# A change to a kernel

A Trainium2 kernel in raw Bass. Each change is traced through the code before it is run; then its result is given, and at the end why.

## The inputs

From the reference program:

~~~python
D_MODEL = 2048
BATCH = 1
SEQ = 512
DEPTH = 1
CHUNK = 64
N_PREV_CHUNKS = 8
BAND = (N_PREV_CHUNKS + 1) * CHUNK
ATTN_HEADS = 8
ATTN_HEAD_DIM = 128
ATTN_WIDTH = ATTN_HEADS * ATTN_HEAD_DIM
REL_CLIP = 128
SSM_WIDTH = D_MODEL // 2
SSM_GROUP = 16
SSM_GROUPS = SSM_WIDTH // SSM_GROUP
SSM_STATE = 64
DT_MIN = 0.001
DT_MAX = 0.1
IN_SPLITS = (ATTN_WIDTH, 2 * ATTN_WIDTH, 3 * ATTN_WIDTH, 3 * ATTN_WIDTH + SSM_WIDTH,
             3 * ATTN_WIDTH + SSM_WIDTH + D_MODEL)
IN_WIDTH = 3 * ATTN_WIDTH + SSM_WIDTH + 2 * D_MODEL
PEER_HEADS = 8
PEER_NKEYS = 128
PEER_EXPERTS = PEER_NKEYS * PEER_NKEYS
PEER_HALF = 128
PEER_QDIM = 2 * PEER_HALF
PEER_TOPK = 16
PEER_BLOCK = 128
PLE_DIM = 256
LN_EPS = 1e-5
kernel_name = "hybrid_chunk_attn_s5_peer_deepnorm"
~~~

The reference program's inputs, by name, type and shape:

~~~text
x: float32 [1, 512, 2048]
p: float32 [1, 1, 512, 256]
ln_in_g: float32 [2048]
ln_in_b: float32 [2048]
w_in: float32 [1, 2048, 8192]
attn_rel_bias: float32 [1, 8, 257]
ssm_lam_re: float32 [1, 64, 64]
ssm_lam_im: float32 [1, 64, 64]
ssm_log_dt: float32 [1, 64]
ssm_b_re: float32 [1, 64, 64, 16]
ssm_b_im: float32 [1, 64, 64, 16]
ssm_c_re: float32 [1, 64, 16, 64]
ssm_c_im: float32 [1, 64, 16, 64]
ssm_d: float32 [1, 64, 16]
w_ssm_glu: float32 [1, 1024, 1024]
w_attn_up: float32 [1, 1024, 2048]
w_ssm_up: float32 [1, 1024, 2048]
w_mix_out: float32 [1, 2048, 2048]
ln1_g: float32 [1, 2048]
ln1_b: float32 [1, 2048]
w_peer_q: float32 [1, 2048, 2048]
peer_sub_keys: float32 [1, 8, 2, 128, 128]
peer_u: float32 [1, 16384, 2048]
peer_v: float32 [1, 16384, 2048]
ple_w_in: float32 [1, 256, 2048]
ple_norm_g: float32 [1, 2048]
ple_w_gate: float32 [1, 2048, 2048]
ln2_g: float32 [1, 2048]
ln2_b: float32 [1, 2048]
~~~

## The kernel

This version passes the check below. Parts that the changes do not touch are left out, as marked.

~~~python
import concourse.bass as bass
import numpy as np
from concourse import mybir
F32 = mybir.dt.float32
F32R = mybir.dt.float32r
U32 = mybir.dt.uint32
ALU = mybir.AluOpType
ACT = mybir.ActivationFunctionType
AX = mybir.AxisListType
P = 128
S = 512
D = 2048
TT = S // P
DC = D // P
HEADS, DH = 8, 128
W2 = 1024
WC = W2 // P
GROUPS, GCH, ST = 64, 16, 64
LC = 8
NC = S // LC
CB_G = 8
CB_Q = CB_G // 2
QN = GROUPS // 2
RH, NK, TOPK = 8, 128, 16
# ... lines 25 to 32 stand in the diff
PAIRS = SB // 2
LAST_ORDER = ((0, 0), (0, 1), (1, 0), (1, 1), (0, 2), (1, 2))
# ... lines 35 to 43 left out
SL = 2048
HALF = SL // 2
N_IN = 64
N_GLU = 4
N_UP = 16
N_OUT, N_Q, N_GATE = 16, 16, 16
N_U, N_V = 128, 128
AT_GLU = N_IN
AT_UP = AT_GLU + N_GLU
AT_OUT = AT_UP + N_UP
AT_Q = AT_OUT + N_OUT
AT_GATE = AT_Q + N_Q
AT_U = AT_GATE + N_GATE
AT_V = AT_U + N_U
N_SLABS = AT_V + N_V
BLK_GLU = N_IN + 1
BLK_UP = BLK_GLU + 2 * N_GLU
BLK_OUT = BLK_UP + 2 * N_UP
# ... lines 62 to 68 stand in the diff
ROUND = 1.5 * 2.0**23
PI_F32 = 3.1415925
# ... lines 71 to 82 left out
        last = eng.scalar_tensor_tensor(o_im, ta, -1.0, tb, ALU.mult, ALU.subtract)
    else:
        last = eng.tensor_tensor(o_im, ta, tb, ALU.add)
    eng.drain()
    return last
def build_trunk(nc, x, p_t, vecs, weights, band_ext, lam_re, lam_im, log_dt, b_in, c_in, d_skip,
                keys_t, ple_w, out):
    kb = 1024
    base = 1152
    ring_at, a_at = base, base + 48 * kb
    c_at = a_at + 64 * kb
    k_at = c_at + 32 * kb
    w_at = k_at + 2 * kb
    def sb(name, shape, at, dt=F32):
        return nc.alloc_sbuf_tensor_at(name, shape, dt, offset=int(at))
    def w(name, shape, at_kb, dt=F32):
        return sb(name, shape, w_at + at_kb * kb, dt)
    raw = [sb(f"raw{i}", [P, SL], ring_at + 8 * kb * i) for i in range(2)]
    whi = [sb(f"whi{i}", [P, SL], ring_at + 16 * kb + 8 * kb * i, F32R) for i in range(2)]
# ... lines 102 to 162 left out
    res = sb("res", [P, TT, D], a_at)
# ... lines 164 to 170 left out
    h1_hi = w("h1_hi", [P, DC, S], 0, F32R)
    h1_lo = w("h1_lo", [P, DC, S], 32, F32R)
# ... lines 173 to 178 left out
    mt = [w(f"mt{i}", [P, S], 70 + 2 * i) for i in range(2)]
# ... lines 180 to 210 left out
    act_in = [sb(f"act_in{k}", [P, 4, SD], a_at + (32 + 12 * k) * kb) for k in range(2)]
    gate_in = [sb(f"gate_in{k}", [P, 4, SD], a_at + (38 + 12 * k) * kb) for k in range(2)]
    ew_hi = [[sb(f"ew_hi0{k}", [P, 4, SD], c_at + 12 * k * kb, F32R) for k in range(2)],
             [w("ew_hi10", [P, 4, SD], 24, F32R), w("ew_hi11", [P, 4, SD], 54, F32R)]]
    ew_lo = [[sb(f"ew_lo0{k}", [P, 4, SD], c_at + (6 + 12 * k) * kb, F32R) for k in range(2)],
# ... lines 216 to 221 stand in the diff
    cell_f = w("cell_f", [P, PICKS], 67)
    cell_u = w("cell_u", [P, PICKS], 67.5, U32)
# ... lines 224 to 226 left out
    ln2_g = w("ln2_g", [P, D], 32)
    ln2_b = w("ln2_b", [P, D], 40)
    ps = [nc.alloc_psum_tensor(f"bank{i}", [P, S], F32) for i in range(8)]
    ps_p, ps_s, ps_t, ps_x, ps_y = ps[0:2], ps[2:4], ps[4:6], ps[6], ps[7]
    ps_pt = [ps_t[0], ps_t[1], ps_s[0], ps_s[1]]
# ... lines 232 to 237 stand in the diff
    act_d = dram("act_d", [SB, P, 4, SD])
    gates_d = dram("gates_d", [SB, 4, P, SD])
    act_last_d = dram("act_last_d", [EB, P, P])
    v_rows_d = dram("v_rows_d", [SB, 4, P, 4, 512])
    band_d = dram("band_d", [HEADS, P, 2 * P])
    y_d = dram("y_d", [P, CB_G, NC])
    sem = {}
    def sm(name):
        sem[name] = nc.alloc_semaphore(name)
        return sem[name]
    raw_landed = [sm("raw_landed0"), sm("raw_landed1")]
    hi_made, lo_made, blk_done, evac = sm("hi_made"), sm("lo_made"), sm("blk_done"), sm("evac")
# ... lines 250 to 258 left out
    turn_hi, turn_lo, h0_stored = sm("turn_hi"), sm("turn_lo"), sm("h0_stored")
# ... lines 260 to 263 left out
    k_zeroed, k_stored, toep_landed = sm("k_zeroed"), sm("k_stored"), sm("toep_landed")
# ... lines 265 to 269 left out
    g_stored = [sm("g_stored0"), sm("g_stored1")]
# ... lines 271 to 274 left out
    mt_turned, mt_used = sm("mt_turned"), sm("mt_used")
# ... lines 276 to 278 left out
    picks_made, exps_made, places_made = sm("picks_made"), sm("exps_made"), sm("places_made")
    zeros_made, zeros_laid = sm("zeros_made"), sm("zeros_laid")
    gate_placed = [sm(f"gate_placed{t}") for t in range(TD)]
    act_stored = [sm("act_stored0"), sm("act_stored1")]
# ... lines 283 to 285 left out
    branch_made = sm("branch_made")
    rows_laid, tables_made = sm("rows_laid"), sm("tables_made")
# ... lines 288 to 293 stand in the diff
    def wait_tile(engine, first, t):
        if t in POOL_TILES[first]:
            engine.wait_ge(pool_h_ready, pool_count(first) + POOL_TILES[first].index(t) + 1)
# ... lines 297 to 302 stand in the diff
            queue.dma_start(v_rows_d[bass.ds(sbn, 1), :, :, c, :].rearrange("a i p n -> p (a i) n"),
                            weights[bass.ds(AT_V + 4 * sbn + c, 1), :, :].rearrange("a p (i n) -> (a p) i n", i=4)
                            ).then_inc(rows_laid, 16)
        @block.sync
        def _(sp):
            def load_slab(n, slot):
                sp.wait_ge(lo_made, 2 * n + 1)
                sp.dma_start(raw[slot][:, :], weights[bass.ds(n, 1), :, :].rearrange("a p n -> (a p) n")
                             ).then_inc(raw_landed[slot], 16)
# ... lines 312 to 370 left out
            sp.wait_ge(merged, DC + 1)
# ... lines 372 to 388 left out
            with sp.Fori(AT_Q // 2 + 1, AT_GATE // 2 + 1) as j:
                for s in range(2):
                    load_slab(2 * j + s, s)
            sp.wait_ge(zeros_made, 1)
            with sp.Fori(0, N_GATE // 2) as j:
                for s in range(2):
                    load_slab(AT_GATE + 2 + 2 * j + s, s)
# ... lines 396 to 441 stand in the diff
                if second:
                    sp.wait_ge(ew_made, 8 * (J + 1) + 1)
# ... lines 444 to 452 left out
            for h in range(2):
                sp.wait_ge(act_stored[h], 32 * (EB // 2) + 16)
# ... lines 455 to 461 left out
            for nth, t in enumerate(LN2_ORDER):
                sp.wait_ge(h_ready, 2 * TT - pool_count(2) + nth + 1)
                sp.dma_start(out[t * P:(t + 1) * P, :], res[:, t, :]).then_inc(out_stored, 16)
# ... lines 465 to 467 left out
        def _(pool):
# ... lines 469 to 475 left out
                               pattern=[[-1, P]], channel_multiplier=1).then_inc(ident_made, 1)
            pool.sem_inc(lo_made, 3)
# ... lines 478 to 484 stand in the diff
                pool.drain()
                pool.tensor_tensor(out_, prm[:, 19, :], b, op1)
# ... lines 487 to 509 left out
            def low_part(j, slot):
                for half in range(2):
                    part = slice(half * HALF, (half + 1) * HALF)
                    pool.wait_ge(hi_made, 4 * j + 2 * slot + half + 1)
                    pool.tensor_tensor(wlo[slot][:, part], raw[slot][:, part],
                                       whi[slot][:, part].bitcast(F32), ALU.subtract).then_inc(lo_made, 1)
# ... lines 516 to 556 left out
            def low_parts(first, end):
                with pool.Fori(first, end) as j:
                    for slot in range(2):
                        low_part(j, slot)
            def biases(b, first):
                for n, t in enumerate(POOL_TILES[first]):
                    pool.wait_ge(gained, pool_count(first) + n + 1)
# ... lines 564 to 570 stand in the diff
            for k in range(PICKS):
                for t in range(TD):
# ... lines 573 to 580 left out
            def gather_acts(batch):
                for k in range(8 * batch, 8 * batch + 8):
                    pool.indirect_dma_start(out=act_p[:, k:k + 1], out_offset=None, in_=cells_d,
                                            in_offset=bass.IndirectOffsetOnAxis(ap=cell_u[:, k:k + 1], axis=0)
                                            ).then_inc(act_landed, 16)
            def gather_row(k):
                pool.indirect_dma_start(out=row[k % ROWS][:, :], out_offset=None, in_=experts_d,
                                        in_offset=bass.IndirectOffsetOnAxis(ap=expert_u[:, k:k + 1], axis=0)
# ... lines 589 to 594 stand in the diff
            gather_acts(0)
            for k in range(1, PICKS):
# ... lines 597 to 603 left out
        def _(act):
            copy = ACT.Copy
            def normalise(tiles, first, t, nth=None):
                act.wait_ge(rstd_ready, TT * first + (t if nth is None else nth) + 1)
                act.activation(tiles[:, t, :], tiles[:, t, :], ACT.Identity, bias=shift[:, t:t + 1],
                               scale=rstd[:, t:t + 1]).then_inc(xn_ready, 1)
            def std_of(first, t, nth=None):
                act.wait_ge(var_ready, TT * first + (t if nth is None else nth) + 1)
# ... lines 612 to 615 left out
            def turned_hi(dst, first):
                for t in range(TT):
                    for g in range(4):
                        act.wait_ge(turned, 16 * (first - 1) + 4 * t + g + 1)
                        act.activation(dst[:, 4 * g:4 * g + 4, t * P:(t + 1) * P],
                                       ps[4 * (t % 2) + g][:, :].rearrange("p (c t) -> p c t", c=4),
                                       copy).then_inc(turn_hi, 1)
# ... lines 623 to 628 left out
            def first_hi(slot, half):
                act.wait_ge(raw_landed[slot], 16)
                part = slice(half * HALF, (half + 1) * HALF)
# ... lines 632 to 653 left out
            def head(i, begins):
                def split_next(b):
                    nxt = b + 1
                    slot = nxt % 2
                    act.wait_ge(raw_landed[slot], 16 * (4 * i + nxt // 2 + 1))
                    act.wait_ge(blk_done, 8 * i + b + 1)
                    for half in range(2):
                        cols = slice(half * HALF, (half + 1) * HALF)
# ... lines 662 to 751 left out
            def next_hi(at, j, s, used_sem, used):
                slot = (s + 1) % 2
                act.wait_ge(raw_landed[slot], 16 * (at // 2 + j + 1 + s))
                act.wait_ge(used_sem, used)
                for half in range(2):
                    part = slice(half * HALF, (half + 1) * HALF)
# ... lines 758 to 786 left out
            for t in range(TT):
                act.dma_start(res[:, t, :], h0_d[t]).then_inc(res_landed, 16)
            def projections(at, blk0, o0, func, start=0, end=DC // 2, more=None):
                with act.Fori(start, end) as j:
                    for s in range(2):
                        o = 2 * j + s
                        next_hi(at, j, s, blk_done, blk0 + o)
                        act.wait_ge(blk_done, blk0 + o + 1)
                        act.wait_ge(mt_turned, o0 + o + 1)
                        act.activation(mt[s][:, :], ps_p[s][:, :], func).then_inc(evac, 1)
# ... lines 797 to 799 left out
            def embedding_out(q):
                t, c = q // 4, q % 4
                act.wait_ge(pw_done, q + 1)
                act.activation(emb[:, t, c * 512:(c + 1) * 512], ps[2 + q % 2][:, :], copy).then_inc(pw_evac, 1)
# ... lines 804 to 813 left out
            def squares(o):
                act.drain()
                act.activation(junk[:, :], emb[:, :, :].rearrange("p t d -> p (t d)")[:, bass.ds(o * 1024, 1024)],
                               ACT.Square, accum_out=sq_sum[:, bass.ds(o, 1)]).then_inc(sq_made, 1)
            projections(AT_Q, BLK_Q, N_OUT, copy, 0, DC // 4, squares)
            projections(AT_Q, BLK_Q, N_OUT, copy, DC // 4, DC // 2)
# ... lines 820 to 857 stand in the diff
                        act.activation(whi[slot][:, part], raw[slot][:, part], copy).then_inc(hi_made, 1)
                    if last:
                        continue
                    for b in ((0, 1) if m == 0 else (m + 1,) if m < 7 else ()):
                        act.wait_ge(ew_mul, 8 * J + b + 1)
                        act.activation(ew_hi[nxt][b // 4][:, b % 4, :], ew[:, b % 4, :], copy).then_inc(ew_hi_made, 1)
# ... lines 864 to 872 left out
        def _(pe):
            def block_of(bank, slot, n, rhs_hi, rhs_lo, chunk_ready=None, by_dve=None):
                if by_dve is not None:
                    pe.wait_ge(dve_lo_made, by_dve + 1)
                for half in range(2):
                    if by_dve is None:
                        pe.wait_ge(lo_made, 2 * n + half + 4)
                    for c in range(8 * half, 8 * half + 8):
                        cols = slice(c * P, (c + 1) * P)
                        if chunk_ready is not None:
                            chunk_ready(c)
                        pe.matmul(bank[:, :], whi[slot][:, cols], rhs_hi[:, c, :], start=c == 0, stop=False)
                        pe.matmul(bank[:, :], whi[slot][:, cols], rhs_lo[:, c, :], start=False, stop=False)
                        last = pe.matmul(bank[:, :], wlo[slot][:, cols], rhs_hi[:, c, :], start=False,
                                         stop=c == DC - 1)
                last.then_inc(blk_done, 1)
# ... lines 889 to 912 left out
            def first_block():
                for c in range(DC):
                    if c % 8 == 0:
                        pe.wait_ge(lo_made, c // 8 + 4)
                    cols = slice(c * P, (c + 1) * P)
# ... lines 918 to 1020 left out
            def two_blocks(n, slot, blk, rhs, pieces=False):
                for half in range(2):
# ... lines 1023 to 1026 left out
                    hi, lo = rhs[half]
                    for c in range(WC):
                        if pieces and c % 2 == 0:
                            pe.wait_ge(split_lo_made, c // 2 + 1)
                        part = slice(half * HALF + c * P, half * HALF + (c + 1) * P)
# ... lines 1032 to 1043 left out
            def projections(at, blk0, o0, rhs_hi, rhs_lo, second, chunk_ready=None):
# ... lines 1045 to 1047 left out
                def then(o, s):
                    pe.wait_ge(evac, blk0 + o - BLK_GLU + 3)
                    pe.wait_ge(mt_used, o0 + o + 1)
                    second(o, s).then_inc(mt_turned, 1)
# ... lines 1052 to 1072 left out
            for q in range(16):
# ... lines 1074 to 1076 left out
                for k in range(2):
                    last = pe.matmul(ps[2 + q % 2][:, :], p_sb[:, k, t * P:(t + 1) * P],
                                     pw_sb[:, k, c * 512:(c + 1) * 512], start=k == 0, stop=k == 1)
                last.then_inc(pw_done, 1)
            pe.wait_ge(pw_evac, 16)
# ... lines 1082 to 1096 stand in the diff
                    if c == 1:
                        pe.wait_ge(evac, BLK_V - BLK_GLU + 2)
                    in_turn = [(k, t) for k in range(2) for t in range(TD)]
# ... lines 1100 to 1106 stand in the diff
                        for b in range(4):
                            rows = slice(t * P, (t + 1) * P)
                            part = slice(b * 512, (b + 1) * 512)
                            pe.matmul(bank[:, :], hi[:, b, rows], whi[k][:, part], start=k == 0 and b == 0, stop=False)
# ... lines 1111 to 1120 left out
        def _(dve):
            def tt(o, a, b, op):
                return dve.tensor_tensor(o, a, b, op)
            def quarter(tiles, t, c):
                dve.bn_stats(stat[:, t, c, :], tiles[:, t, c * 512:(c + 1) * 512])
            def variance(t):
                dve.bn_aggr(mv[:, t, :], stat[:, t, :, :].rearrange("p a b -> p (a b)"))
                dve.drain()
                dve.tensor_scalar(std[:, t:t + 1], mv[:, t, 1:2], EPS, None, ALU.add).then_inc(var_ready, 1)
            def scale(first, t, nth=None):
                dve.wait_ge(std_ready, TT * first + (t if nth is None else nth) + 1)
# ... lines 1132 to 1135 left out
            def gain(tiles, g, first, t, nth=None):
                dve.wait_ge(xn_ready, TT * (first - 1) + (t if nth is None else nth) + 1)
# ... lines 1138 to 1163 left out
            def ts(o, a, s0, s1, op0, op1=None):
# ... lines 1165 to 1427 left out
            with dve.Fori(0, RH) as j:
# ... lines 1429 to 1451 left out
                at = bass.ds(j * TOPK, TOPK)
# ... lines 1453 to 1462 left out
            with dve.Fori(0, RH) as j:
                at, one, two = bass.ds(j * TOPK, TOPK), bass.ds(2 * j, 1), bass.ds(2 * j + 1, 1)
# ... lines 1465 to 1489 left out
            dve.wait_ge(zeros_laid, 16 * SB)
# ... lines 1491 to 1497 left out
            def weighted(p):
                return tt(ew[:, p % 4, :], act_in[p // 4][:, p % 4, :], gate_in[p // 4][:, p % 4, :], ALU.mult)
            def weighted_lo(nxt, p):
# ... lines 1501 to 1510 stand in the diff
                weighted(p)
                dve.drain()
# ... lines 1513 to 1529 stand in the diff
                tt(part, part, ps[4 * ((c + 1) % 2) + t][:, :], ALU.add).then_inc(v_added, 1)
            def pick_weights(J):
                dve.wait_ge(act_landed, 128 * (J + 1))
                at = slice(8 * J, 8 * J + 8) if isinstance(J, int) else bass.ds(8 * J, 8)
                tt(w_now[:, :], act_p[:, at], gate_p[:, at], ALU.mult)
            def add_pick(J, i):
                dve.drain()
                dve.wait_ge(row_landed[i % ROWS], 16 * (8 // ROWS * J + i // ROWS + 1))
                dve.scalar_tensor_tensor(res[:, TD, :], row[i % ROWS][:, :], w_now[:, i:i + 1], res[:, TD, :],
                                         ALU.mult, ALU.add).then_inc(row_used, 1)
# ... lines 1540 to 1571 left out
            J = PAIRS - 1
# ... lines 1573 to 1659 left out
~~~

## The check

Each version is built for the chip and then run in the instruction-level simulator with its race detector on. The run must end, and the outputs must be finite and agree with the reference within bounds. A version can fail by a data race, a semaphore race, a deadlock, NaN or inf, wrong values, a read of memory that it has not written, or a refusal by the build. The simulator fills memory that was never written with NaN and refuses most reads of bytes that still belong to an earlier tile.

## Change 1, to the kernel above

~~~diff
--- before.py
+++ after.py
@@ -25,8 +25,7 @@
 EB = NK
 SB = EB // 4
 GATES_AT = 2
-DVE_FROM = 12
-AUX_AT, EW_AT = 96, 108
+U_PLAIN, U_LATE = 16, 12
 TD = TT - 1
 SD = TD * P
 SB_EARLY = HEADS
@@ -62,7 +61,15 @@
 BLK_Q = BLK_OUT + N_OUT
 BLK_GATE = BLK_Q + N_Q
 BLK_U = BLK_GATE + N_GATE
-BLK_V = BLK_U + N_U
+BLK_V = BLK_U + U_PLAIN + U_LATE
+FAST = (N_U - U_PLAIN - U_LATE) // 2
+FAST_G = FAST // 2
+RAW_FAST = AT_U // 2 + U_PLAIN // 2
+RAW_LATE = RAW_FAST + FAST_G
+RAW_V = RAW_LATE + U_LATE // 2
+HI_LATE = 2 * (AT_U + U_PLAIN)
+ALL_PRODUCTS = 7 + 7 * FAST
+HN = S // 2
 TWO_PI_1 = 6.28125
 TWO_PI_2 = float(np.round((2 * np.pi - TWO_PI_1) * 2.0**19) / 2.0**19)
 TWO_PI_3 = float(2 * np.pi - TWO_PI_1 - TWO_PI_2)
@@ -216,6 +223,25 @@
              [w("ew_lo10", [P, 4, SD], 48, F32R), w("ew_lo11", [P, 4, SD], 60, F32R)]]
     ew = sb("ew", [P, 4, SD], c_at + 24 * kb)
     row = [sb("row0", [P, D], a_at + 56 * kb)] + [w(f"row{i}", [P, D], 8 * (i - 1)) for i in range(1, ROWS)]
+    def block_sb(name, at, dt=F32):
+        return sb(name, [P, HALF], at, dt)
+    x_raw = [sb(f"x_raw{i}", [P, SL], a_at + (48 + 8 * i) * kb) for i in range(2)]
+    prod_at = [(ring_at + 16 * kb, ring_at + 32 * kb), (ring_at + 20 * kb, ring_at + 36 * kb),
+               (c_at, c_at + 4 * kb), (c_at + 8 * kb, c_at + 12 * kb), (c_at + 20 * kb, c_at + 24 * kb),
+               (ring_at + 24 * kb, ring_at + 40 * kb), (ring_at + 28 * kb, ring_at + 44 * kb)]
+    p_hi = [block_sb(f"p_hi{k}", at[0], F32R) for k, at in enumerate(prod_at)]
+    p_lo = [block_sb(f"p_lo{k}", at[1], F32R) for k, at in enumerate(prod_at)]
+    p_sum = [block_sb(f"p_sum{k}", at[1]) for k, at in enumerate(prod_at)]
+    t_at = [a_at + 48 * kb, a_at, a_at + 16 * kb, a_at + 32 * kb]
+    t_hi = [sb(f"t_hi{n}", [P, WC, HN], at, F32R) for n, at in enumerate(t_at)]
+    t_lo = [sb(f"t_lo{n}", [P, WC, HN], at + 8 * kb, F32R) for n, at in enumerate(t_at)]
+    t_sum = [sb(f"t_sum{n}", [P, WC, HN], at + 8 * kb) for n, at in enumerate(t_at)]
+    x1 = w("x1", [P, HN], 64)
+    x2 = w("x2", [P, HN], 65)
+    u3 = w("u3", [P, HN], 74)
+    u4 = w("u4", [P, HN], 75)
+    c_1 = sb("c_1", [P, S], c_at + 28 * kb)
+    c_2 = sb("c_2", [P, S], c_at + 16 * kb)
     zeros = w("zeros", [P, SD], 66)
     expert_f = w("expert_f", [P, PICKS], 66)
     expert_u = w("expert_u", [P, PICKS], 66.5, U32)
@@ -232,6 +258,8 @@
     def dram(name, shape):
         return nc.dram_tensor(name, shape, F32, kind="Internal").ap()
     h0_d = dram("h0_d", [TT, P, D])
+    res_d = dram("res_d", [TT, P, D])
+    h12_d = dram("h12_d", [2, P, WC, HN])
     gate_d = dram("gate_d", [2 * DC, P, S])
     u_d = dram("u_d", [P, LC, NC])
     k_d = dram("k_d", [GCH, CB_G, (2 * LC - 1) * GCH])
@@ -288,6 +316,11 @@
     act_landed, row_used = sm("act_landed"), sm("row_used")
     row_landed = [sm(f"row_landed{i}") for i in range(ROWS)]
     dve_lo_made = sm("dve_lo_made")
+    x_raw_landed = [sm("x_raw_landed0"), sm("x_raw_landed1")]
+    res_stored, res_back, h12_stored, h12_back = sm("res_stored"), sm("res_back"), sm("h12_stored"), sm("h12_back")
+    t_summed, t_rounded, t_made, t1_moved = sm("t_summed"), sm("t_rounded"), sm("t_made"), sm("t1_moved")
+    summed, prod_hi, prod_lo, prod_done = sm("summed"), sm("prod_hi"), sm("prod_lo"), sm("prod_done")
+    x1_made, outs_added, e_made = sm("x1_made"), sm("outs_added"), sm("e_made")
     ew_mul, ew_hi_made = sm("ew_mul"), sm("ew_hi_made")
     def pool_count(first):
         return sum(len(POOL_TILES[n]) for n in range(first))
@@ -297,6 +330,16 @@
         else:
             others = [u for u in range(TT) if u not in POOL_TILES[first]]
             engine.wait_ge(h_ready, TT * first - pool_count(first) + others.index(t) + 1)
+    def fast_raw(h, i):
+        return raw[i] if h == 0 else x_raw[i]
+    def fast_quarters(h):
+        return (fast_raw(h, 0)[:, 0:HALF], fast_raw(h, 0)[:, HALF:], fast_raw(h, 1)[:, 0:HALF],
+                fast_raw(h, 1)[:, HALF:])
+    def wait_fast_raw(engine, g, h, i):
+        if h == 0:
+            engine.wait_ge(raw_landed[i], 16 * (RAW_FAST + g + 1))
+        else:
+            engine.wait_ge(x_raw_landed[i], 16 * (g + 1))
     block = nc.Block()
     with block:
         def lay_rows(queue, sbn, c):
@@ -396,46 +439,74 @@
                 for z in range(4):
                     sp.dma_start(gates_d[bass.ds(4 * j + z, 1)].rearrange("a b p t -> p (a b) t"),
                                  zeros[:, :].unsqueeze(1).to_broadcast([P, 4, SD])).then_inc(zeros_laid, 16)
-            with sp.Fori(AT_U // 2 + 1, (AT_U + DVE_FROM + 2) // 2) as j:
-                for s in range(2):
-                    load_slab(2 * j + s, s)
-            def load_expert_keys(n, slot):
-                sp.wait_ge(dve_lo_made, n - 2 - DVE_FROM + 1)
-                sp.dma_start(raw[slot][:, :], weights[bass.ds(AT_U + n, 1), :, :].rearrange("a p n -> (a p) n")
-                             ).then_inc(raw_landed[slot], 16)
-            with sp.Fori((DVE_FROM + 2) // 2, AUX_AT // 2) as j:
-                for s in range(2):
-                    load_expert_keys(2 * j + s, s)
+            saves = ([(res_d[t], res[:, t, :], res_stored) for t in range(TT)]
+                     + [(h12_d[n], tile[:, 0:WC, HN:].bitcast(F32), h12_stored) for n, tile in enumerate((h1_hi, h1_lo))])
+            sp.wait_ge(turn_lo, 16)
+            for n in range(2, U_PLAIN + 2):
+                load_slab(AT_U + n, n % 2)
+                if 4 <= n < 10:
+                    to, of, stored = saves[n - 4]
+                    if n == 4:
+                        sp.wait_ge(picks_made, 1)
+                    sp.dma_start(to, of).then_inc(stored, 16)
+            def load_fast(n, h, i):
+                sp.dma_start(fast_raw(h, i)[:, :], weights[bass.ds(n, 1), :, :].rearrange("a p n -> (a p) n")
+                             ).then_inc(raw_landed[i] if h == 0 else x_raw_landed[i], 16)
+            def load_pair(g, h):
+                for i in range(2):
+                    sp.wait_ge(prod_lo, 14 * g + 7 * h + 5 + 2 * i)
+                    load_fast(AT_U + U_PLAIN + 4 + 4 * g + 2 * h + i, h, i)
+            sp.wait_ge(t1_moved, 1)
+            for i in range(2):
+                load_fast(AT_U + U_PLAIN + 2 + i, 1, i)
+            with sp.Fori(0, FAST_G - 1) as g:
+                for h in range(2):
+                    load_pair(g, h)
+            load_pair(FAST_G - 1, 0)
+            sp.wait_ge(h12_stored, 32)
+            sp.wait_ge(prod_done, ALL_PRODUCTS - 3)
+            for n, tile in enumerate((h1_hi, h1_lo)):
+                sp.dma_start(tile[:, 0:WC, HN:].bitcast(F32), h12_d[n]).then_inc(h12_back, 16)
+            def load_late(n):
+                sp.wait_ge(dve_lo_made, n - 2 + 1)
+                sp.dma_start(raw[n % 2][:, :],
+                             weights[bass.ds(AT_V - U_LATE + n, 1), :, :].rearrange("a p n -> (a p) n")
+                             ).then_inc(raw_landed[n % 2], 16)
             def load_aux(sbn, k):
                 sp.dma_start(act_in[k][:, :, :], act_d[bass.ds(sbn, 1)].rearrange("a p b t -> (a p) b t")
                              ).then_inc(aux_landed[k], 16)
                 sp.dma_start(gate_in[k][:, :, :], gates_d[bass.ds(sbn, 1)].rearrange("a b p t -> p (a b) t")
                              ).then_inc(aux_landed[k], 16)
+            load_late(2)
             for t in range(TD):
                 sp.wait_ge(gate_placed[t], 16 * PICKS)
             for h in range(2):
                 sp.wait_ge(act_stored[h], 32 * 8 + 16)
+            sp.wait_ge(prod_done, ALL_PRODUCTS)
             load_aux(0, 0)
+            load_late(3)
             load_aux(1, 1)
-            with sp.Fori(AUX_AT // 2, (EW_AT + 8) // 2) as j:
-                for s in range(2):
-                    load_expert_keys(2 * j + s, s)
+            sp.wait_ge(res_stored, 16 * TT)
+            for t in range(TT):
+                load_late(4 + t)
+                sp.dma_start(res[:, t, :], res_d[t]).then_inc(res_back, 16)
+            load_late(8)
+            load_late(9)
             sp.wait_ge(ew_made, 4 + 1)
             load_aux(2, 0)
-            with sp.Fori((EW_AT + 8) // 2, N_U // 2) as j:
-                for s in range(2):
-                    load_expert_keys(2 * j + s, s)
+            load_late(10)
+            load_late(11)
             sp.wait_ge(ew_made, 8 + 1)
             load_aux(3, 1)
-            load_expert_keys(N_U, 0)
+            load_late(U_LATE)
             def expert_slab(J, m):
                 sp.dma_start(raw[m % 2][:, :],
                              weights[bass.ds(AT_V + 8 * J + 4 * (m % 2) + m // 2, 1), :, :].rearrange("a p n -> (a p) n")
                              ).then_inc(raw_landed[m % 2], 16)
             def load_expert_slab(J, m):
-                sp.wait_ge(dve_lo_made, N_U - DVE_FROM + 8 * J + m - 1)
+                sp.wait_ge(dve_lo_made, U_LATE + 8 * J + m - 1)
                 expert_slab(J, m)
-            sp.wait_ge(dve_lo_made, N_U - DVE_FROM)
+            sp.wait_ge(dve_lo_made, U_LATE)
             expert_slab(0, 1)
             def expert_pair(J, second, first, follows):
                 load_expert_slab(J, 2)
@@ -478,7 +549,8 @@
             for counter, credits in ((evac, 2), (mt_turned, 2), (mt_used, 2), (v_added, 2 * TD), (blk_done, 1),
                                      (ef_made, 1), (max_made, 1), (pv_done, 1),
                                      (glu_made, 1), (merged, 1), (ew_made, 1), (v_done, 1), (g_stored[0], 16),
-                                     (g_stored[1], 16), (k_stored, 16), (act_stored[0], 16), (act_stored[1], 16)):
+                                     (g_stored[1], 16), (k_stored, 16), (act_stored[0], 16), (act_stored[1], 16),
+                                     (prod_done, 7), (outs_added, 14), (e_made, 4)):
                 pool.sem_inc(counter, credits)
             def scalar_then(out_, a, scalar, b, op0, op1):
                 pool.tensor_scalar(prm[:, 19, :], a, scalar, None, op0)
@@ -564,7 +636,7 @@
                     pool.tensor_tensor(res[:, t, :], res[:, t, :], b[:, :], ALU.add).then_inc(pool_h_ready, 1)
             low_parts(2, AT_Q // 2)
             biases(ln_b, 1)
-            low_parts(AT_Q // 2, (AT_U + DVE_FROM) // 2)
+            low_parts(AT_Q // 2, (AT_U + U_PLAIN) // 2)
             places_d = gates_d.rearrange("a b p t -> (a b p t)").unsqueeze(1)
             pool.wait_ge(places_made, 1)
             pool.wait_ge(zeros_laid, 16 * SB)
@@ -589,6 +661,7 @@
                                         ).then_inc(row_landed[k % ROWS], 16)
             pool.wait_ge(tables_made, 1)
             pool.wait_ge(rows_laid, 16 * N_V)
+            pool.wait_ge(prod_done, ALL_PRODUCTS)
             gather_row(0)
             for h in range(2):
                 pool.wait_ge(act_stored[h], 32 * (EB // 2) + 16)
@@ -820,38 +893,118 @@
             act.wait_ge(ms_ready, 1)
             act.activation(sq_tot[:, :], sq_tot[:, :], ACT.Sqrt).then_inc(rms_ready, 1)
             projections(AT_GATE, BLK_GATE, N_OUT + N_Q, ACT.Sigmoid)
-            def experts(j, lays=True):
+            def expert_hi(slot, landed):
+                act.wait_ge(raw_landed[slot], 16 * landed)
+                for half in range(2):
+                    part = slice(half * HALF, (half + 1) * HALF)
+                    act.activation(whi[slot][:, part], raw[slot][:, part], copy).then_inc(hi_made, 1)
+            def store_acts(j, s):
+                e = 4 * j + s
+                act.drain()
+                act.dma_start(act_d[bass.ds(j, 1), :, s, :].rearrange("a p t -> (a p) t"),
+                              mt[s % 2][:, 0:SD]).then_inc(act_stored[s % 2], 16)
+                act.dma_start(act_last_d[bass.ds(e, 1), :, :].rearrange("a p t -> (a p) t"),
+                              mt[s % 2][:, SD:S]).then_inc(act_stored[s % 2], 16)
+            def expert_out(j, s, blk):
+                act.wait_ge(blk_done, blk + 1)
+                act.wait_ge(mt_turned, N_OUT + N_Q + N_GATE + 2)
+                act.wait_ge(act_stored[s % 2], 32 * (2 * j + s // 2) + 16)
+                act.activation(mt[s % 2][:, :], ps_p[s % 2][:, :], ACT.Gelu_apprx_tanh).then_inc(evac, 1)
+                store_acts(j, s)
+            def experts(j, lasts=False):
                 for s in range(4):
                     e = 4 * j + s
-                    slot = (s + 1) % 2
-                    act.wait_ge(raw_landed[slot], 16 * (AT_U // 2 + 2 * j + (s + 1) // 2 + 1))
-                    act.wait_ge(blk_done, BLK_U + e)
-                    for half in range(2):
-                        part = slice(half * HALF, (half + 1) * HALF)
-                        act.activation(whi[slot][:, part], raw[slot][:, part], copy).then_inc(hi_made, 1)
-                    act.wait_ge(blk_done, BLK_U + e + 1)
-                    act.wait_ge(mt_turned, N_OUT + N_Q + N_GATE + 2)
-                    act.wait_ge(act_stored[s % 2], 32 * (2 * j + s // 2) + 16)
-                    act.activation(mt[s % 2][:, :], ps_p[s % 2][:, :], ACT.Gelu_apprx_tanh).then_inc(evac, 1)
-                    act.drain()
-                    act.dma_start(act_d[bass.ds(j, 1), :, s, :].rearrange("a p t -> (a p) t"),
-                                  mt[s % 2][:, 0:SD]).then_inc(act_stored[s % 2], 16)
-                    act.dma_start(act_last_d[bass.ds(e, 1), :, :].rearrange("a p t -> (a p) t"),
-                                  mt[s % 2][:, SD:S]).then_inc(act_stored[s % 2], 16)
-                    if lays:
-                        lay_rows(act, j + SB_EARLY, s)
+                    if lasts and s == 3:
+                        first_products()
+                    else:
+                        act.wait_ge(blk_done, BLK_U + e)
+                        expert_hi((s + 1) % 2, AT_U // 2 + 2 * j + (s + 1) // 2 + 1)
+                    expert_out(j, s, BLK_U + e)
+                    lay_rows(act, j + SB_EARLY, s)
+                    if lasts and s < 2:
+                        for n in ((2, 1), (3, 0))[s]:
+                            act.wait_ge(t_summed, {2: 1, 1: 2, 3: 3, 0: 4}[n])
+                            act.activation(t_hi[n][:, :, :], t_sum[n][:, :, :], copy).then_inc(t_rounded, 1)
+            def round_product(k, of):
+                act.activation(p_hi[k][:, :], of, copy).then_inc(prod_hi, 1)
+            def round_sum(k, g, h):
+                act.wait_ge(summed, 8 * g + 4 * h + {2: 1, 1: 2, 3: 3, 6: 4}[k])
+                act.wait_ge(prod_done, 14 * g + 7 * h + k + 1)
+                round_product(k, fast_quarters(h)[2] if k == 6 else p_sum[k][:, :])
+            def round_quarter(k, g, h):
+                of, i = {0: (0, 0), 4: (1, 0), 5: (3, 1)}[k]
+                wait_fast_raw(act, g, h, i)
+                act.wait_ge(prod_done, 14 * g + 7 * h + k + 1)
+                round_product(k, fast_quarters(h)[of])
+            def first_products():
+                act.wait_ge(blk_done, BLK_U + U_PLAIN - 1)
+                round_quarter(0, 0, 0)
+                for k in (2, 1, 3):
+                    round_sum(k, 0, 0)
+                round_quarter(4, 0, 0)
+            def block_out(i, g, h):
+                act.wait_ge(outs_added, 14 * g + 7 * h + (21, 20)[i])
+                act.wait_ge(act_stored[i], 32 * (U_PLAIN // 2 + 2 * g + h) + 16)
+                act.activation(mt[i][:, :], (c_1, c_2)[i][:, :], ACT.Gelu_apprx_tanh).then_inc(e_made, 1)
+                store_acts(U_PLAIN // 4 + g, 2 * h + i)
+            def fast_pair(g, h, begins=False, ends=False, lays=True):
+                bank = ps[4:8] if h == 0 else ps[0:4]
+                done = 14 * g + 7 * h + 7
+                ng, nh = (g, 1) if h == 0 else (g + 1, 0)
+                round_sum(6, g, h)
+                if not begins:
+                    block_out(0, *((g - 1, 1) if h == 0 else (g, 0)))
+                act.wait_ge(prod_done, done + 1)
+                act.wait_ge(outs_added, 14 * g + 7 * h + 12)
+                act.activation(x1[:, :], bank[0][:, 0:HN], copy).then_inc(x1_made, 1)
+                if begins:
+                    act.wait_ge(t_made, 4)
+                    act.activation(h1_hi[:, 0:WC, HN:], t_hi[0][:, :, :], copy)
+                    act.activation(h1_lo[:, 0:WC, HN:], t_lo[0][:, :, :], copy).then_inc(t1_moved, 1)
+                if not ends:
+                    round_quarter(0, ng, nh)
+                    for k in (2, 1, 3):
+                        round_sum(k, ng, nh)
+                if ends:
+                    act.wait_ge(prod_done, done + 2)
+                    expert_hi(0, RAW_LATE + 1)
+                else:
+                    round_quarter(4, ng, nh)
+                    round_quarter(5, ng, nh)
+                block_out(1, g, h)
+                if lays:
+                    for i in range(2):
+                        lay_rows(act, U_PLAIN // 4 + g + SB_EARLY, 2 * h + i)
             with act.Fori(0, GATES_AT - 1) as j:
                 experts(j)
             act.wait_ge(picks_made, 1)
             act.activation(sel_g[:, :, :], sel_g[:, :, :], ACT.Exp).then_inc(exps_made, 1)
-            with act.Fori(GATES_AT - 1, SB - SB_EARLY) as j:
+            with act.Fori(GATES_AT - 1, U_PLAIN // 4 - 1) as j:
                 experts(j)
-            with act.Fori(SB - SB_EARLY, SB) as j:
-                experts(j, False)
+            experts(U_PLAIN // 4 - 1, True)
+            act.wait_ge(blk_done, BLK_U + U_PLAIN)
+            round_quarter(5, 0, 0)
+            for h in range(2):
+                fast_pair(0, h, h == 0)
+            with act.Fori(1, SB - SB_EARLY - U_PLAIN // 4) as g:
+                for h in range(2):
+                    fast_pair(g, h)
+            with act.Fori(SB - SB_EARLY - U_PLAIN // 4, FAST_G - 1) as g:
+                for h in range(2):
+                    fast_pair(g, h, lays=False)
+            for h in range(2):
+                fast_pair(FAST_G - 1, h, ends=h == 1, lays=False)
+            block_out(0, FAST_G - 1, 1)
+            with act.Fori(0, U_LATE // 4) as j:
+                for s in range(4):
+                    n = 4 * j + s
+                    act.wait_ge(blk_done, BLK_U + U_PLAIN + n)
+                    expert_hi((s + 1) % 2, RAW_LATE + 2 * j + (s + 1) // 2 + 1)
+                    expert_out(j + SB - U_LATE // 4, s, BLK_U + U_PLAIN + n)
             def expert_pair(J, nxt, last):
                 for m in range(7 if last else 8):
                     slot = (m + 1) % 2
-                    act.wait_ge(raw_landed[slot], 16 * (AT_V // 2 + 4 * J + (m + 1) // 2 + 1))
+                    act.wait_ge(raw_landed[slot], 16 * (RAW_V + 4 * J + (m + 1) // 2 + 1))
                     act.wait_ge(v_done, TD * (8 * J + m) + 1)
                     for half in range(2):
                         part = slice(half * HALF, (half + 1) * HALF)
@@ -1082,15 +1235,53 @@
             turn(res, 1)
             projections(AT_Q, BLK_Q, N_OUT, h1_hi, h1_lo, key_scores, turned_ready(1))
             projections(AT_GATE, BLK_GATE, N_OUT + N_Q, h1_hi, h1_lo, turn_block)
-            def experts(j, by_dve):
+            def experts(j, late):
                 for s in range(4):
                     e = 4 * j + s
-                    pe.wait_ge(evac, BLK_U + e - BLK_GLU + 1)
-                    block_of(ps_p[s % 2], s % 2, AT_U + e, h1_hi, h1_lo, None, e - DVE_FROM if by_dve else None)
-            with pe.Fori(0, DVE_FROM // 4) as j:
+                    pe.wait_ge(evac, BLK_U + (U_PLAIN if late else 0) + e - BLK_GLU + 1)
+                    block_of(ps_p[s % 2], s % 2, AT_U + e, h1_hi, h1_lo, None, e if late else None)
+            with pe.Fori(0, U_PLAIN // 4) as j:
                 experts(j, False)
-            with pe.Fori(DVE_FROM // 4, SB) as j:
+            def product(region, k, right):
+                hi, lo = right
+                for c in range(WC):
+                    cols = slice(c * P, (c + 1) * P)
+                    pe.matmul(region, p_hi[k][:, cols], hi[:, c, :], start=c == 0, stop=False)
+                    pe.matmul(region, p_hi[k][:, cols], lo[:, c, :], start=False, stop=False)
+                    last = pe.matmul(region, p_lo[k][:, cols], hi[:, c, :], start=False, stop=c == WC - 1)
+                last.then_inc(prod_done, 1)
+            b_11, b_21, b_22, t_1 = ([tile[:, cs, ts] for tile in (h1_hi, h1_lo)] for cs, ts in (
+                (slice(0, WC), slice(0, HN)), (slice(WC, DC), slice(0, HN)), (slice(WC, DC), slice(HN, S)),
+                (slice(0, WC), slice(HN, S))))
+            t_2, t_3, t_4 = ((t_hi[n], t_lo[n]) for n in (1, 2, 3))
+            def fast_pair(g, h, begins=False):
+                p_lo_at = 14 * g + 7 * h
+                bank = ps[4:8] if h == 0 else ps[0:4]
+                pe.wait_ge(outs_added, 14 * g + 7 * h + 7)
+                for k, right in enumerate((b_11, t_2, t_3, t_1, b_21, t_4, b_22)):
+                    if begins and k == 1:
+                        pe.wait_ge(t_made, 4)
+                    if begins and k == 3:
+                        pe.wait_ge(t1_moved, 1)
+                    pe.wait_ge(prod_lo, p_lo_at + k + 1)
+                    if k == 4:
+                        pe.wait_ge(x1_made, 2 * g + h + 1)
+                    elif k > 4:
+                        pe.wait_ge(outs_added, 14 * g + 7 * h + 10 + k)
+                    product(bank[k % 4][:, HN * (k // 4):HN * (k // 4 + 1)], k, right)
+            pe.wait_ge(mt_used, N_OUT + N_Q + N_GATE + 2)
+            pe.wait_ge(evac, BLK_U + U_PLAIN - BLK_GLU + 1)
+            fast_pair(0, 0, True)
+            pe.wait_ge(evac, BLK_U + U_PLAIN - BLK_GLU + 2)
+            fast_pair(0, 1)
+            with pe.Fori(1, FAST_G) as g:
+                for h in range(2):
+                    fast_pair(g, h)
+            pe.wait_ge(h12_back, 32)
+            pe.wait_ge(outs_added, 7 * FAST + 13)
+            with pe.Fori(0, U_LATE // 4) as j:
                 experts(j, True)
+            pe.wait_ge(outs_added, 7 * FAST + 14)
             def expert_pair(J, now, last):
                 pe.wait_ge(ew_made, 8 * (J + 1) + 1)
                 for c in range(4):
@@ -1100,7 +1291,7 @@
                     for k, t in LAST_ORDER if last and c == 3 else in_turn:
                         bank = ps[4 * ((c + 1) % 2) + t]
                         if t == 0:
-                            pe.wait_ge(dve_lo_made, N_U - DVE_FROM + 8 * J + 2 * c + k + 1)
+                            pe.wait_ge(dve_lo_made, U_LATE + 8 * J + 2 * c + k + 1)
                         if k == 0:
                             pe.wait_ge(v_added, TD * (4 * J + c) + t + 1)
                         hi, lo = ew_hi[now][k], ew_lo[now][k]
@@ -1501,10 +1692,10 @@
                 hi, lo = ew_hi[nxt][p // 4], ew_lo[nxt][p // 4]
                 tt(lo[:, p % 4, :], ew[:, p % 4, :], hi[:, p % 4, :].bitcast(F32), ALU.subtract).then_inc(ew_made, 1)
             def low_part_of(n, slot):
-                dve.wait_ge(hi_made, 2 * AT_U + 2 * n + 2)
+                dve.wait_ge(hi_made, HI_LATE + 2 * n + 2)
                 tt(wlo[slot][:, :], raw[slot][:, :], whi[slot][:, :].bitcast(F32), ALU.subtract).then_inc(dve_lo_made, 1)
             def low_part(J, m):
-                low_part_of(N_U + 8 * J + m, m % 2)
+                low_part_of(U_LATE + 8 * J + m, m % 2)
             def first_weights(p):
                 if p % 4 == 0:
                     dve.wait_ge(aux_landed[p // 4], 32)
@@ -1513,17 +1704,119 @@
                 dve.tensor_copy(ew_hi[0][p // 4][:, p % 4, :], ew[:, p % 4, :])
                 dve.drain()
                 weighted_lo(0, p)
-            with dve.Fori(DVE_FROM // 2, EW_AT // 2) as j:
-                for s in range(2):
-                    low_part_of(2 * j + s, s)
+            b_11, b_12, b_21, b_22 = ([tile[:, cs, ts].bitcast(F32) for tile in (h1_hi, h1_lo)] for cs, ts in (
+                (slice(0, WC), slice(0, HN)), (slice(0, WC), slice(HN, S)), (slice(WC, DC), slice(0, HN)),
+                (slice(WC, DC), slice(HN, S))))
+            s_1, s_2, s_3, s_4 = (t_sum[n][:, :, :] for n in range(4))
+            dve.wait_ge(res_stored, 16 * TT)
+            tt(s_1, b_12[0], b_12[1], ALU.add)
+            dve.drain()
+            tt(s_3, b_22[0], s_1, ALU.subtract)
+            tt(s_1, s_1, b_11[0], ALU.subtract)
+            dve.drain()
+            tt(s_3, s_3, b_22[1], ALU.add).then_inc(t_summed, 1)
+            dve.drain()
+            tt(s_2, s_3, b_11[0], ALU.add)
+            dve.drain()
+            tt(s_2, s_2, b_11[1], ALU.add).then_inc(t_summed, 1)
+            dve.drain()
+            tt(s_4, b_21[0], s_2, ALU.subtract)
+            dve.drain()
+            tt(s_4, s_4, b_21[1], ALU.add).then_inc(t_summed, 1)
+            tt(s_1, s_1, b_11[1], ALU.subtract).then_inc(t_summed, 1)
+            dve.drain()
+            for nth, n in enumerate((2, 1, 3, 0)):
+                dve.wait_ge(t_rounded, nth + 1)
+                tt(t_lo[n][:, :, :], t_sum[n][:, :, :], t_hi[n][:, :, :].bitcast(F32), ALU.subtract).then_inc(t_made, 1)
+            HI_ORDER = (0, 2, 1, 3, 4, 5, 6)
+            def product_lo(k, g, h):
+                a11, a12, a21, a22 = fast_quarters(h)
+                dve.wait_ge(prod_hi, 14 * g + 7 * h + HI_ORDER.index(k) + 1)
+                dve.wait_ge(prod_done, 14 * g + 7 * h + k + 1)
+                of = {0: a11, 4: a12, 5: a22, 6: a21}[k] if k in (0, 4, 5, 6) else p_sum[k][:, :]
+                tt(p_lo[k][:, :], of, p_hi[k][:, :].bitcast(F32), ALU.subtract).then_inc(prod_lo, 1)
+            def sums_2_1(g, h):
+                a11, a12, a21, a22 = fast_quarters(h)
+                for i in range(2):
+                    wait_fast_raw(dve, g, h, i)
+                dve.wait_ge(prod_done, 14 * g + 7 * h + 3)
+                tt(p_sum[2][:, :], a11, a21, ALU.subtract).then_inc(summed, 1)
+                dve.drain()
+                tt(p_sum[1][:, :], a22, p_sum[2][:, :], ALU.subtract).then_inc(summed, 1)
+                dve.drain()
+            def sums_3_6(g, h):
+                a11, a12, a21, a22 = fast_quarters(h)
+                dve.wait_ge(prod_done, 14 * g + 7 * h + 4)
+                tt(p_sum[3][:, :], p_sum[1][:, :], a11, ALU.add).then_inc(summed, 1)
+                tt(a21, a12, p_sum[1][:, :], ALU.subtract).then_inc(summed, 1)
+                dve.drain()
+            def out_12(g, h):
+                bank = ps[4:8] if h == 0 else ps[0:4]
+                dve.wait_ge(prod_done, 14 * g + 7 * h + 14)
+                tt(c_1[:, HN:], u4[:, :], bank[2][:, HN:], ALU.add).then_inc(outs_added, 1)
+            def fast_pair(g, h, begins=False, ends=False):
+                bank = ps[4:8] if h == 0 else ps[0:4]
+                done = 14 * g + 7 * h + 7
+                ng, nh = (g, 1) if h == 0 else (g + 1, 0)
+                if not begins:
+                    out_12(*((g - 1, 1) if h == 0 else (g, 0)))
+                product_lo(6, g, h)
+                if not ends:
+                    product_lo(0, ng, nh)
+                dve.wait_ge(x1_made, 2 * g + h + 1)
+                dve.wait_ge(prod_done, done + 2)
+                tt(x2[:, :], x1[:, :], bank[1][:, 0:HN], ALU.add).then_inc(outs_added, 1)
+                dve.drain()
+                dve.wait_ge(prod_done, done + 3)
+                tt(u3[:, :], x2[:, :], bank[2][:, 0:HN], ALU.add).then_inc(outs_added, 1)
+                dve.drain()
+                if not ends:
+                    sums_2_1(ng, nh)
+                dve.wait_ge(prod_done, done + 4)
+                dve.wait_ge(e_made, 4 * g + 2 * h + 3)
+                tt(c_2[:, HN:], u3[:, :], bank[3][:, 0:HN], ALU.add).then_inc(outs_added, 1)
+                tt(u4[:, :], x2[:, :], bank[3][:, 0:HN], ALU.add).then_inc(outs_added, 1)
+                if not ends:
+                    sums_3_6(ng, nh)
+                    for k in (1, 2, 3):
+                        product_lo(k, ng, nh)
+                else:
+                    low_part_of(0, 0)
+                    dve.drain()
+                dve.wait_ge(prod_done, done + 5)
+                dve.wait_ge(e_made, 4 * g + 2 * h + 4)
+                tt(c_1[:, 0:HN], x1[:, :], bank[0][:, HN:], ALU.add).then_inc(outs_added, 1)
+                if not ends:
+                    product_lo(4, ng, nh)
+                dve.wait_ge(prod_done, done + 6)
+                tt(c_2[:, 0:HN], u3[:, :], bank[1][:, HN:], ALU.add).then_inc(outs_added, 1)
+                if not ends:
+                    product_lo(5, ng, nh)
+            dve.wait_ge(blk_done, BLK_U + U_PLAIN - 1)
+            sums_2_1(0, 0)
+            product_lo(0, 0, 0)
+            sums_3_6(0, 0)
+            for k in (1, 2, 3, 4):
+                product_lo(k, 0, 0)
+            dve.wait_ge(blk_done, BLK_U + U_PLAIN)
+            product_lo(5, 0, 0)
+            for h in range(2):
+                fast_pair(0, h, h == 0)
+            with dve.Fori(1, FAST_G - 1) as g:
+                for h in range(2):
+                    fast_pair(g, h)
+            for h in range(2):
+                fast_pair(FAST_G - 1, h, ends=h == 1)
+            out_12(FAST_G - 1, 1)
+            for n in range(1, 3):
+                low_part_of(n, n % 2)
             for p in range(8):
-                low_part_of(EW_AT + p, p % 2)
+                low_part_of(3 + p, (3 + p) % 2)
                 first_weights(p)
             dve.drain()
-            with dve.Fori((EW_AT + 8) // 2, N_U // 2) as j:
-                for s in range(2):
-                    low_part_of(2 * j + s, s)
+            low_part_of(U_LATE - 1, (U_LATE - 1) % 2)
             low_part(0, 0)
+            dve.wait_ge(res_back, 16 * TT)
             def evacuate(J, c, t, done):
                 dve.wait_ge(v_done, TD * (8 * J + 2 * c) + done + 1)
                 part = res[:, t, c * 512:(c + 1) * 512]
~~~

### Trace

1. The diff in order.
 - Constants: DVE_FROM, AUX_AT and EW_AT go; U_PLAIN=16, U_LATE=12, FAST=50, FAST_G=25, RAW_FAST=74, RAW_LATE=99, RAW_V=105, HI_LATE=296, ALL_PRODUCTS=357. BLK_V becomes 153+28=181.
 - SBUF: x_raw, p_hi/p_lo/p_sum, t_hi/t_lo/t_sum, x1, x2, u3, u4, c_1, c_2 over the ring, a_at, c_at and w regions.
 - DRAM: res_d, h12_d. New semaphores for the saves, sums, products and outputs.
 - SP: slab loads, six saves, pair loads, restores, late loads.
 - Pool: credits prod_done 7, outs_added 14, e_made 4; low parts end at slab 148; gather_row(0) waits for all products.
 - ACT: rounding of products, outputs, the move of t_hi[0]/t_lo[0] into h1.
 - PE: seven 256-column products per pair on banks 4-7 or 0-3, then late blocks.
 - DVE: t sums, weight sums, output sums, late low parts.

2. Is the algebra right? p_sum[2]=a11-a21, p_sum[1]=a22-p_sum[2], p_sum[3]=p_sum[1]+a11, and a21 becomes a12-p_sum[1]. On the right s_3=b22-b12, s_2=s_3+b11, s_4=b21-s_2, s_1=b12-b11. With the right sides (b_11, t_2, t_3, t_1, b_21, t_4, b_22) this is Winograd's seven-product form, with the sign of the fourth T folded in. The outputs x1+bank0hi, u4+bank2hi, u3+bank1hi and u3+bank3lo are C11, C12, C21 and C22. The values agree.

3. Slab counters. Slabs 0..149 put 75 loads on each slot, and the pair at g=0, h=0 waits for RAW_FAST+1=75. load_pair(24,0) brings late slabs 0 and 1, count 100=RAW_LATE+1. load_late(12) gives slot 0 its 106th, which late n=11 waits for as 99+4+2+1. expert_slab(0,1) gives slot 1 its 106th, RAW_V+1. hi_made: 148 slabs give 296, so late slab 0 is at 298. These agree.

4. raw reuse. prod_lo rises in the order 0..6. raw[0] is last read by product_lo(4), the fifth, and `5 + 2 * i` gives 5 for i=0. raw[1] is last read by product_lo(6), the seventh, and i=1 gives 7. Both loads are ordered.

5. PSUM. Product 4 writes bank[0] hi after x1_made. Product 5 writes bank[1] after outs_added 14g+7h+15, the x2 add. Product 6 writes bank[2] after +16, the u3 add. A pair begins at outs_added 14g+7h+7, which means the pair two back is complete. The late blocks wait for 363, which covers the hi reads of banks 0 and 1, and V work waits for 364. By the Trainium skill's PSUM page `start` clears bits, not data, so the finished lo half of a bank survives product 4's start. No bank meets two engines.

6. Output buffers. e_made 4g+2h+3 at pair (0,1) is 5, credits 4 plus block_out(1,0,0), so c_2 is free. The +4 wait is 6, after block_out(0,0,0), so c_1 is free. x1 is rewritten after outs_added 7q+12, its last reader in the previous pair. act_stored counts 16+32(8+q) hold for each slot.

7. Cycles. ACT in pair q rounds product 6, then waits for out_12 of the previous pair. DVE performs out_12 first, waiting for a product whose high and low parts were already made. SP's waits point backward too. No cycle appears in a first, middle or last pair.

8. Ring handover at the end. whi[0] covers p_hi[0] and p_hi[1], guarded by prod_done done+2. whi[1] covers p_hi[5] and p_hi[6]; its blk_done wait is already met, but `block_out(0, FAST_G - 1, 1)` waits for outs_added 364, which follows product 6. DVE writes wlo[1] after out_12. The ew tile overlaps c_1 from p=2, after a hi_made wait that follows that block_out. Closed.

9. Restores. res tiles return after prod_done 357, past the last PE read of t_2, t_3 and t_4. h12 returns at prod_done 354, which is seven credits plus 49 pairs plus products 0..3, so t_1 has been read. PE waits for h12_back 32 and DVE for res_back 64. gather_row(0) and load_aux(0,0) also follow 357. The highest new address is u4's end: 1152+(146+76)*1024=228480 bytes, below 229376. What else lives in a_at+32 kb onward or in w 64..66 during this phase is in lines left out.

10. The saves. SP at n=4..7 issues `(res_d[t], res[:, t, :], res_stored)`, and at n=8 and 9 reads `tile[:, 0:WC, HN:]` of h1_hi and h1_lo into h12_d, incrementing h12_stored. Overwriting res is gated: DVE has `dve.wait_ge(res_stored, 16 * TT)` before any t_sum write. What gates overwriting the h1 quarter?

11. The overwrite is in ACT's fast_pair(0,0): `act.wait_ge(t_made, 4)`, then `act.activation(h1_hi[:, 0:WC, HN:], t_hi[0]...)` and the same for h1_lo. h12_stored is a new name, so its uses are all in the diff: the increments on the two saves, and `sp.wait_ge(h12_stored, 32)` on SP after the pair loads. Neither ACT, DVE nor PE waits for it.

12. Does another chain order it? t_made comes from DVE, whose relevant wait is res_stored 64, the four DMAs issued before the h12 saves. prod_done and outs_added come from PE and DVE, neither of which waits for h12_stored. ACT also waits for raw_landed of slabs AT_U+16 and AT_U+17, issued later on the same SP queue. The Trainium skill's DMA page states that completion is not FIFO per issuing engine and that the ordering available is the completion semaphore. A later slab's landing therefore does not prove that the save has finished reading. SP's own h12_stored wait follows load_pair(24,0), almost all pairs after ACT's write, and orders only the restore.

13. Is the time gap an order? The saves are issued at n=8 and 9, and about eight plain blocks pass before the move, so the saved values would most likely be right. Still, a DMA read of h1[:, 0:8, 256:512] and an ACT write of the same bytes stand with no path between them. Only a rule treating same-queue DMAs as completing in order would hide it.

14. Weighing. Arithmetic, counters, banks and cycles hold up. The one fault found is the missing edge from the h12 saves to ACT's overwrite, present on every schedule. The forecast is a reported data race on h1_hi / h1_lo, with finite and probably right values otherwise. The remaining doubt is whether the detector credits the later slab landings on the same queue.

Verdict before the run: it fails with a data race (chance of passing: 30 in 100).

### Result

The version passed the check. It also gave the right result on a Trainium2 chip.

## Why change 1 passed

A near version failed with a data race:

~~~text
RaceCondition: Single-core race (core 0)
READ(u4_222) without proper synchronization with prior op WRITE(u4_222) which is DVE instruction #2537, but this READ is only synchronized with DVE instructions through #2535.
Prior Instruction I-13009 : DVE TensorTensor out=[dt.float32@u4_222_set:[[256, 128], [1, 256]]] in=[dt.float32@x2_220_set:[[256, 128], [1, 256]], dt.float32@bank3_set:[[512, 128], [1, 256]]] op=AluOpType.add  update:S[outs_added]++1
[cut]
~~~

From that version to this one:

~~~diff
--- before.py
+++ after.py
@@ -1783,4 +1783,5 @@
                 else:
                     low_part_of(0, 0)
+                    dve.drain()
                 dve.wait_ge(prod_done, done + 5)
                 dve.wait_ge(e_made, 4 * g + 2 * h + 4)
~~~

The easy place to break is `u4` in the last pair. DVE writes it with `tt(u4[:, :], x2[:, :], bank[3][:, 0:HN], ALU.add)`, and `out_12` reads it back on DVE with `tt(c_1[:, HN:], u4[:, :], bank[2][:, HN:], ALU.add)`. In every other pair `sums_3_6` stands between them and ends in `dve.drain()`. With `ends` true that call is skipped, and only the added `dve.drain()` after `low_part_of(0, 0)` covers the write before `out_12(FAST_G - 1, 1)`.

The near version lacks exactly that line. Its message names the `u4` write as DVE #2537 and says the read is synchronized only through #2535. The rule comes from the message: a same-engine read needs its writer synchronized, even with later DVE ops between. `out_12` waits on PE's `prod_done`, which does not cover it. The Trainium skill's Vector page reports that one intervening DVE op removed the stale read it measured; three tensor ops intervene here, so harm to the near version on a chip is unclear and not run.

The h12 saves hold too. ACT's `round_quarter(0, 0, 0)` waits for `raw_landed[0]` at 16 * 75 = 1200, a later load on the same SP queue, before it overwrites the h1 quarter.

The trace in hindsight. Step 12 went wrong: "A later slab's landing therefore does not prove that the save has finished reading." It used the page's warning about completion not being FIFO and left out the neighbouring rule of the DMA page: within one queue of one SDMA engine, when a later descriptor completes, an earlier one has finished reading, though not writing. The hazard is a read by the save before an ACT write, so that rule applies. Save and slab load both have 128 partitions outermost, so by the page k is 16 for each, and the full count of 1200 covers all 16 engines. Steps 13 and 14 inherit the error: "no path between them" and "present on every schedule" are false. So is step 13's "Only a rule treating same-queue DMAs as completing in order would hide it": the weaker rule, that the earlier read is finished, is enough.

No step visited the DVE drains. Step 7 followed `out_12` only for cycles. Comparing the two branches of `if not ends` would have shown that `sums_3_6` supplies the drain for `u4`, and that the `else` branch needs its own. The recounted numbers in steps 3 to 6 and 9 stand.

To carry over. When a peeled last trip of a software pipeline skips a helper, check that each same-engine write the helper's drain covered still has one before its read. For an overwrite after a DMA read, check whether a waited later DMA on the same queue uses all the same engines: it proves the read done.
